# A change to a kernel

A Trainium2 kernel in Tile for eight cores. Each change is traced through the code before it is run; then its result is given, and at the end why.

## The inputs

From the reference program:

~~~python
D_MODEL = 1024
BATCH = 1
SEQ = 512
DEPTH = 2
HY_WIDTH = D_MODEL // 4
HY_GROUPS = 4
ATT_WIDTH = D_MODEL // 2
ATT_HEADS = 4
ATT_HEAD_DIM = ATT_WIDTH // (2 * ATT_HEADS)
POOL_WINDOWS = (2, 4, 8, 16)
POOL_WIDTH = D_MODEL - HY_WIDTH - ATT_WIDTH
POOL_GROUP = POOL_WIDTH // len(POOL_WINDOWS)
IN_WIDTH = 3 * HY_WIDTH + 3 * ATT_WIDTH + POOL_WIDTH
ROPE_THETA = 500000.0
ROPE_DIM = ATT_HEAD_DIM // 4
Q_BLOCK = 128
HY_EMB = 33
HY_BANDS = (HY_EMB - 1) // 2
HY_FILTER_HIDDEN = 64
HY_DECAY_TARGET = 1e-2
HY_FAST_DECAY = 0.3
HY_SLOW_DECAY = 1.5
HY_SHIFT = 0.0
N_GROUPS = 4
EXPERTS_PER_GROUP = 4
N_EXPERTS = N_GROUPS * EXPERTS_PER_GROUP
TOP_K_IN_GROUP = 2
D_EXPERT = 256
PLE_DIM = 256
LN_EPS = 1e-5
RMS_EPS = 1e-5
DN_ALPHA = (2 * DEPTH) ** 0.25
DN_BETA = (8 * DEPTH) ** -0.25
kernel_name = 'hybrid_hyena_diffattn_pool_hmoe_encoder'
~~~

The reference program's inputs, by name, type and shape, before any split over the cores:

~~~text
x: bfloat16 [1, 512, 1024]
p: bfloat16 [2, 1, 512, 256]
ln0_g: bfloat16 [1024]
ln0_b: bfloat16 [1024]
w_in: bfloat16 [2, 1024, 2560]
hy_conv_w: bfloat16 [2, 3, 768]
hy_conv_b: bfloat16 [2, 768]
hy_fw1: bfloat16 [2, 33, 64]
hy_fb1: bfloat16 [2, 64]
hy_freq1: bfloat16 [2, 64]
hy_fw2: bfloat16 [2, 64, 64]
hy_fb2: bfloat16 [2, 64]
hy_freq2: bfloat16 [2, 64]
hy_fw3: bfloat16 [2, 64, 512]
hy_bias: bfloat16 [2, 256]
att_lq1: bfloat16 [2, 64]
att_lk1: bfloat16 [2, 64]
att_lq2: bfloat16 [2, 64]
att_lk2: bfloat16 [2, 64]
att_subln_g: bfloat16 [2, 128]
pool_w: bfloat16 [2, 4, 64, 64]
pool_b: bfloat16 [2, 4, 64]
pool_scale: bfloat16 [2, 256]
w_out: bfloat16 [2, 1024, 1024]
ln1_g: bfloat16 [2, 1024]
ln1_b: bfloat16 [2, 1024]
moe_wgc: bfloat16 [2, 1024, 4]
moe_bgc: bfloat16 [2, 4]
moe_wgf: bfloat16 [2, 1024, 16]
moe_bgf: bfloat16 [2, 16]
moe_w1: bfloat16 [2, 16, 1024, 256]
moe_w3: bfloat16 [2, 16, 1024, 256]
moe_w2: bfloat16 [2, 16, 256, 1024]
ple_wg: bfloat16 [2, 1024, 1024]
ple_bg: bfloat16 [2, 1024]
ple_wp: bfloat16 [2, 256, 1024]
ln2_g: bfloat16 [2, 1024]
ln2_b: bfloat16 [2, 1024]
~~~

## The kernel

This version passes the check below. Parts that the changes do not touch are left out, as marked.

~~~python
import math
import ml_dtypes
import numpy as np
import concourse.bass as bass
from concourse import mybir
BF = mybir.dt.bfloat16
I32 = mybir.dt.int32
ET = mybir.EngineType
F32 = mybir.dt.float32
ALU = mybir.AluOpType
ACT = mybir.ActivationFunctionType
AX = mybir.AxisListType
RG = [list(range(8))]
# ... lines 14 to 28 left out
def _consts():
    n = 512
    i = np.arange(n, dtype=np.float64)
    th = np.pi / n * np.outer(i + 0.5, i + 0.5)
    cs = np.concatenate([np.cos(th), np.sin(th)], axis=1)
    cs = cs.reshape(4, 128, 1024).transpose(1, 0, 2).reshape(128, 4096)
    t = np.linspace(0.0, 1.0, n)
    wpos = 2.0 * math.pi * i / n
    bands = np.linspace(1e-4, 15, 16)
    zT = np.concatenate(
        [t[None], np.cos(wpos[None] * bands[:, None]), -np.sin(wpos[None] * bands[:, None])], axis=0
    ).astype(np.float32)
    dmax, dmin = math.log(1e-2) / 0.3, math.log(1e-2) / 1.5
    deltas = np.linspace(dmin, dmax, 256)
    wf = np.exp(-t[:, None] * np.abs(deltas)[None, :])
    wb = wf.copy()
    wb[0] = 0.0
    win = np.zeros((8, 128, 4, 64), np.float32)
    for r in range(8):
        both = np.concatenate([wf[:, 32 * r : 32 * r + 32], wb[:, 32 * r : 32 * r + 32]], axis=1)
        win[r] = both.reshape(4, 128, 64).transpose(1, 0, 2)
    win = win.reshape(8 * 128, 256)
    phi = np.pi * (i + 0.5) / 1024.0
    ph = np.stack([np.cos(phi), np.sin(phi)], axis=1) / 512.0
    ph = ph.reshape(4, 128, 2).transpose(1, 0, 2).reshape(128, 8)
    pair = np.zeros((128, 128))
    for p in range(128):
        pair[p, p % 64] = 0.5
        pair[p, p % 64 + 64] = 0.5
    slot = np.broadcast_to(np.arange(64) - 1024.0, (128, 64))
    f32c = np.concatenate([pair, ph, slot], axis=1).astype(np.float32)
    band = np.zeros((4, 512, 512))
    pos = np.arange(512)
    for g, w in enumerate((2, 4, 8, 16)):
        lo = np.clip(pos - w // 2, 0, 511)
        hi = np.clip(pos + w // 2 - 1, 0, 511)
        for tt in range(512):
            band[g, lo[tt] : hi[tt] + 1, tt] = 1.0 / (hi[tt] - lo[tt] + 1)
            band[g, tt, tt] -= 1.0
    bandc = np.zeros((4, 128, 4, 160))
# ... lines 69 to 72 left out
    ident = np.eye(128)
    rot = np.zeros((128, 128))
    for b in (0, 64):
        for m in range(8):
# ... lines 77 to 85 stand in the diff
    cosT, sinT = np.ones((128, 512)), np.zeros((128, 512))
    for b in (0, 64):
        cosT[b : b + 16], sinT[b : b + 16] = np.cos(ang), np.sin(ang)
    ropeq = []
    for c in range(2):
        own = (np.arange(512) % 64) // 32 == c
        ropeq.append(np.concatenate([cosT[:, own], sinT[:, own]], axis=1) * 0.125)
    ropeq = np.concatenate(ropeq, axis=0)
    bfc = np.concatenate([ident, rot, tri, cosT, sinT], axis=1)
    b16 = lambda a: np.ascontiguousarray(a).astype(ml_dtypes.bfloat16)
    return b16(cs), zT, win, f32c, b16(bandc), b16(bfc), b16(ropeq)
def kernel(tc, ins, outs):
    from contextlib import ExitStack
    with ExitStack() as st:
        st.enter_context(tc.manual_schedule())
        _body(tc, ins, outs, st)
def _body(tc, ins, outs, st):
    nc = tc.nc
    V, S, G, T, D = nc.vector, nc.scalar, nc.gpsimd, nc.tensor, nc.sync
    cpool = st.enter_context(tc.sbuf_pool(name="cpool", bufs=1))
    wpool = st.enter_context(tc.sbuf_pool(name="wpool", bufs=1))
    work = st.enter_context(tc.sbuf_pool(name="work", bufs=1))
    rot3 = st.enter_context(tc.sbuf_pool(name="rot3", bufs=2))
    hpool = st.enter_context(tc.sbuf_pool(name="hpool", bufs=1))
# ... lines 110 to 112 left out
    def ps(dt=F32):
        return pp.tile([128, 512 if dt == F32 else 1024], dt, name="ps", tag="ps")
# ... lines 115 to 120 left out
    bfc_d = nc.inline_tensor(bfc_n, name="c_bfc")
    rope_d = nc.inline_tensor(rope_n, name="c_rope")
    Q = D.dma_start
    xt = work.tile([128, 512], BF, name="xt")
    for h in range(2):
        Q(out=xt[64 * h : 64 * h + 64, :], in_=ins["x"][0][:, 512 * h : 512 * h + 512])
    f32c = cpool.tile([128, 200], F32, name="f32c")
    Q(out=f32c[:], in_=f32_d[:, :])
    lngb = cpool.tile([128, 10, 512], BF, name="lngb")
    for j, nm in enumerate(("ln0_g", "ln0_b")):
        for h in range(2):
            Q(out=lngb[64 * h : 64 * h + 64, j, :], in_=ins[nm][512 * h : 512 * h + 512].partition_broadcast(64))
    dpid = D.partition_id()
    spid = S.partition_id() % 2
    bfc = cpool.tile([128, 1536], BF, name="bfc")
    Q(out=bfc[:, 0:512], in_=bfc_d[:, 0:512])
    ident, rotm = bfc[:, 0:128], bfc[:, 128:256]
    tri = bfc[:, 256:384]
    cosT, sinT = bfc[:, 512:1024], bfc[:, 1024:1536]
    pairm, phase = f32c[:, 0:128], f32c[:, 128:136].rearrange("p (a c) -> p a c", a=4)
    slots = f32c[:, 136:200]
    onesf = cpool.tile([128, 128], F32, name="onesf")
    G.memset(onesf[:], 1.0)
    onesm = cpool.tile([128, 128], BF, name="onesm")
    G.memset(onesm[:], 1.0)
    epsc = cpool.tile([128, 2], F32, name="epsc")
    G.memset(epsc[:, 0:1], 1e-6)
    G.memset(epsc[:, 1:2], 1e-5)
    LNEXP, EXPT = "natural_log_exp_and_others", "exp_and_others"
# ... lines 150 to 155 stand in the diff
    def par(name, shape, dt=BF):
        return cpool.tile(shape, dt, name=name)
    P_ = G.dma_start
# ... lines 159 to 163 left out
    for j, nm in enumerate(("hy_fb1", "hy_freq1", "hy_fb2", "hy_freq2")):
        P_(out=fcol[:, j : j + 1], in_=ins[nm][:, :].flatten().unsqueeze(1))
    fw2 = pre.tile([128, 128], BF, name="fw2")
    G.memset(fw2[:], 0.0)
# ... lines 168 to 170 left out
    G.memset(fw3[:], 0.0)
    ropeq = cpool.tile([128, 512], BF, name="ropeq")
    W = [{}, {}]
    def wt(nm, l, shape):
        W[l][nm] = wpool.tile(shape, BF, name=f"{nm}{l}", tag=nm)
        return W[l][nm]
    def load_in(l, dep=None):
        wi = ins["w_in"][l].rearrange("(k p) n -> p k n", p=128)
        qk, hy, vpw = wt("qk", l, [128, 8, 256]), wt("hy", l, [128, 8, 96]), wt("vp", l, [128, 8, 192])
        if dep is not None:
            G.tensor_copy(out=qk[:, :, 0:1], in_=dep)
        Q(out=qk[:, :, 128:256], in_=wi[:, :, bass.ds((dpid // 2) * 128 + 1280, 128)])
        for j in range(3):
            Q(out=hy[:, :, 32 * j : 32 * j + 32], in_=wi[:, :, bass.ds(dpid * 32 + 256 * j, 32)])
    def load_in2(l):
        wi = ins["w_in"][l].rearrange("(k p) n -> p k n", p=128)
        qk, vpw = W[l]["qk"], W[l]["vp"]
# ... lines 188 to 221 left out
        G.tensor_copy(out=cstab[:, :, 0:1], in_=dep[:, 0:4])
# ... lines 223 to 235 left out
    def load_wout(l, sel=range(6), dep=None):
        if sel.start == 0:
            W[l]["out"] = wpool.tile([128, 8, 1024], BF, name=f"out{l}", tag="out")
# ... lines 239 to 250 left out
    def load_w2(l, dep=None):
        W[l]["w2"] = t_ = wpool.tile([128, 2, 2, 1024], BF, name=f"w2{l}", tag="w2")
# ... lines 253 to 262 left out
    def load_router(l):
        wr = wt("wr", l, [128, 8, 20])
        Q(out=wr[:, :, 0:4], in_=ins["moe_wgc"][l].rearrange("(k p) n -> p k n", p=128))
        Q(out=wr[:, :, 4:20], in_=ins["moe_wgf"][l].rearrange("(k p) n -> p k n", p=128))
    def load_gate(l, ks, dep=None):
        if ks.start == 0:
            W[l]["wg"] = wpool.tile([128, 8, 1024], BF, name=f"wg{l}", tag="wg")
        wg = W[l]["wg"]
        if dep is not None:
            G.tensor_copy(out=wg[:, ks, 0:1], in_=dep)
        src = ins["ple_wg"][l].rearrange("(k p) n -> p k n", p=128)
        for k in range(ks.start, ks.stop, 2):
            Q(out=wg[:, k : k + 2, :], in_=src[:, k : k + 2, :])
    def load_experts(l, e, dep=None):
        if e == 0:
            for nm in ("w1", "w3"):
                W[l][nm] = wpool.tile([128, 2, 8, 256], BF, name=f"{nm}{l}", tag=nm)
# ... lines 280 to 284 left out
    rb = par("rb", [1, 2, 20])
    pbg = [None, None]
    def load_pbg(l):
        pbg[l] = wpool.tile([1, 1024], BF, name=f"pbg{l}", tag="pbg")
        Q(out=pbg[l][:], in_=ins["ple_bg"][l : l + 1, :])
    def load_ln(l):
        for j, nm in enumerate(("ln1_g", "ln1_b", "ln2_g", "ln2_b")):
            for h in range(2):
                Q(
                    out=lngb[64 * h : 64 * h + 64, 2 + j + 4 * l, :],
                    in_=ins[nm][l, 512 * h : 512 * h + 512].partition_broadcast(64),
                )
    def load_rest():
# ... lines 298 to 302 left out
        Q(out=rb[:, :, 0:4], in_=ins["moe_bgc"][:, :].unsqueeze(0))
        Q(out=rb[:, :, 4:20], in_=ins["moe_bgf"][:, :].unsqueeze(0))
        load_pbg(0)
        load_router(0)
        load_gate(0, slice(0, 4))
    send2 = cpool.tile([128, 8, 8, 32], BF, name="send2")
    ysb2 = [cpool.tile([128, 1024], BF, name=f"ysb2_{i}") for i in range(2)]
    def late_params():
# ... lines 311 to 341 stand in the diff
            V.scalar_tensor_tensor(
                out=hb[:, cs], in0=t1[:, cs], scalar=rs[:, 1:2], in1=lngb[:, gi + 1, cs], op0=ALU.mult, op1=ALU.add
            )
        return hb, t1, rs
    def finish_residual(hf):
        hi, lo, f = hf
        V.scalar_tensor_tensor(out=lo[:], in0=f[:], scalar=ALPHA, in1=hi[:], op0=ALU.mult, op1=ALU.subtract)
    def residual(t1, rs, gi, late=False):
        hf = f2k.tile([128, 512], F32, name="lnhf", tag="f2k")
        V.scalar_tensor_tensor(
            out=hf[:], in0=t1[:], scalar=rs[:, 1:2], in1=lngb[:, gi + 1, :], op0=ALU.mult, op1=ALU.add
        )
        hi = work.tile([128, 512], BF, name="rhi")
        S.mul(out=hi[:], in_=hf[:], mul=ALPHA)
        lo = work.tile([128, 512], BF, name="rlo")
# ... lines 357 to 373 stand in the diff
                o = 256 * c + 128 * j
# ... lines 375 to 397 stand in the diff
    F["frs"] = frs = pre.tile([128, 4], F32, name="frs")
    def filt0():
        F["p1"] = p1 = ps()
        T.matmul(p1[:], lhsT=F["fw1f"][:], rhs=zT[:], start=True, stop=True)
    def filt_prep():
        S.copy(out=F["fw1f"][:], in_=fw1[:].rearrange("p l h -> p (l h)"))
        for j in (0, 2):
            S.copy(out=fcf[:, j : j + 1], in_=fcol[:, j : j + 1])
            S.mul(out=frs[:, j : j + 1], in_=fcol[:, j + 1 : j + 2], mul=1.0 / (2 * math.pi))
        F["fw2f"] = pre.tile([128, 128], F32, name="fw2f")
    def sin_of(pst, jb, nm, dt):
        a = f2k.tile([128, 512], F32, name="sa", tag="f2k")
        V.tensor_scalar(
            out=a[:], in0=pst[:], scalar1=F["fcf"][:, jb : jb + 1], scalar2=F["frs"][:, jb : jb + 1],
            op0=ALU.add, op1=ALU.mult,
        )
        r = f2k.tile([128, 512], F32, name="sr", tag="f2k")
        V.tensor_scalar(out=r[:], in0=a[:], scalar1=MAGIC, scalar2=None, op0=ALU.add)
        V.scalar_tensor_tensor(out=a[:], in0=r[:], scalar=MAGIC, in1=a[:], op0=ALU.subtract, op1=ALU.subtract)
        o = f2k.tile([128, 512], dt, name=nm, tag="f2k")
        S.activation(out=o[:], in_=a[:], func=ACT.Sin, scale=-2 * math.pi)
# ... lines 419 to 421 left out
    def filt2():
        p2 = ps()
# ... lines 424 to 439 left out
        S.copy(out=hwb[:].rearrange("p a c -> p (a c)"), in_=hw[:].rearrange("p a l c -> p (a l c)"))
# ... lines 441 to 471 left out
        S.activation(out=nr[:], in_=nr[:], func=ACT.Ln, bias=epsc[:, 0:1])
        S.activation(out=nr[:], in_=nr[:], func=ACT.Exp, scale=-0.5)
# ... lines 474 to 496 left out
        G.tensor_scalar(out=hbs[:], in0=hbias[:], scalar1=1.0 / 512.0, scalar2=None, op0=ALU.mult)
        V.tensor_tensor(out=ta[:], in0=sm[:, 0], in1=cph, op=ALU.mult)
        G.tensor_tensor(out=tb[:], in0=sm[:, 1], in1=sph, op=ALU.mult)
        V.tensor_tensor(out=tc_[:], in0=df[:, 0], in1=sph, op=ALU.mult)
        G.tensor_tensor(out=td[:], in0=df[:, 1], in1=cph, op=ALU.mult)
        V.tensor_tensor(out=ta[:], in0=ta[:], in1=tb[:], op=ALU.add)
        V.tensor_tensor(out=ta[:], in0=ta[:], in1=nrb, op=ALU.mult)
        G.tensor_tensor(out=tc_[:], in0=tc_[:], in1=td[:], op=ALU.subtract)
# ... lines 505 to 508 left out
        G.tensor_tensor(out=KAB[:, :, 1].rearrange("p l j n -> p j l n"), in0=tc_[:], in1=nrb, op=ALU.mult)
# ... lines 510 to 513 left out
    def params():
        G.tensor_copy(out=plf[:], in_=plb[:])
        lqp = pre.tile([128, 2, 128], F32, name="lqp")
        G.tensor_tensor(out=lqp[:], in0=lqk[:, 0:4:2, :], in1=lqk[:, 1:4:2, :], op=ALU.mult)
        lqs = pre.tile([128, 4], F32, name="lqs")
        V.tensor_reduce(out=lqs[:], in_=lqp[:].rearrange("p a (l c) -> p (a l) c", l=2), axis=AX.X, op=ALU.add)
        lqe = pre.tile([128, 4], F32, name="lqe")
        S.activation(out=lqe[:], in_=lqs[:], func=ACT.Exp)
        for l in range(2):
            li = 0.8 - 0.6 * math.exp(-0.3 * l)
            V.tensor_tensor(out=lamt[:, l : l + 1], in0=lqe[:, 2 + l : 3 + l], in1=lqe[:, l : l + 1], op=ALU.subtract)
            V.tensor_scalar(out=lamt[:, l : l + 1], in0=lamt[:, l : l + 1], scalar1=-li, scalar2=None, op0=ALU.add)
            V.tensor_scalar(out=subf[:, l : l + 1], in0=subg[:, l : l + 1], scalar1=1.0 - li, scalar2=None, op0=ALU.mult)
    pT = cpool.tile([128, 2, 128], BF, name="pT")
    def p_transpose():
        pst = ps(BF)
        for c in range(2):
            T.transpose(out=pst[:, 128 * c : 128 * c + 128], in_=pin[:, 128 * c : 128 * c + 128], identity=ident)
        S.copy(out=pT[:].rearrange("p c t -> p (c t)"), in_=pst[:, 0:256])
    def ple_proj(l):
        pq = ps()
        for h in range(2):
            for c in range(2):
                T.matmul(
# ... lines 538 to 549 stand in the diff
    S.copy(out=F["fw2f"][:], in_=fw2[:])
    filt1()
    filt2()
    for l in range(2):
        w = W[l]
        first = l == 0
# ... lines 556 to 571 stand in the diff
            in_=pq[:].rearrange("p (r c t) -> p r c t", r=8, c=2)[:, :, bass.ds(spid, 1), :],
        )
        prk = ps()
        T.matmul(prk[:], lhsT=rotm, rhs=kb[:], start=True, stop=True)
        prq = ps()
        T.matmul(prq[:, 0:256], lhsT=rotm, rhs=qb[:], start=True, stop=True)
        q1 = work.tile([128, 256], BF, name="q1")
        V.tensor_tensor(out=q1[:], in0=qb[:], in1=ropeq[:, 0:256], op=ALU.mult)
        vp = work.tile([128, 4, 192], BF, name="vp")
        def vproj(a2):
            pv = ps()
            for b in range(2):
# ... lines 584 to 590 stand in the diff
        if first:
            table(LNEXP)
        k2, kr, q2, qr = kb, k1, qb, q1
        V.tensor_tensor(out=k2[:], in0=prk[:], in1=sinT, op=ALU.mult)
        V.tensor_tensor(out=kr[:], in0=k1[:], in1=k2[:], op=ALU.add)
        if first:
# ... lines 597 to 603 stand in the diff
            V.tensor_copy(out=cwf[:, :, 0:3], in_=cw[:].rearrange("p (l t) -> p l t", l=2))
            V.tensor_copy(out=cwf[:, :, 3], in_=cb[:])
        uc = f2k.tile([96, 512], F32, name="uc", tag="f2k")
        S.activation(out=uc[:], in_=phy[0:96, :], func=ACT.Identity, scale=cwf[:, l, 1:2], bias=cwf[:, l, 3:4])
# ... lines 608 to 611 left out
        for i in range(2):
            for c in range(2):
                pss[i, c] = ps()
# ... lines 615 to 618 left out
        def softmax(i, c):
            n = 2 * i + c
            mx = work.tile([128, 1], F32, name=f"mx{n}")
            V.tensor_reduce(out=mx[:], in_=pss[i, c][:], axis=AX.X, op=ALU.max, negate=True)
            pes[i, c] = work.tile([128, 512], BF, name=f"pe{n}")
            S.activation(out=pes[i, c][:], in_=pss[i, c][:], func=ACT.Exp, bias=mx[:], accum_out=smes[:, n : n + 1])
# ... lines 625 to 631 left out
            df = work.tile([128, 512], BF, name="adf")
# ... lines 633 to 683 left out
        V.tensor_copy(out=ub[:, 511:512], in_=uc[:, 511:512])
# ... lines 685 to 688 left out
        for a in range(4):
            lo, hi = max(0, 128 * a - 16), min(512, 128 * a + 144)
            T.matmul(
                pz[0:64, lo:hi], lhsT=vp[:, a, 128:192], rhs=band[:, a, 0 : hi - lo], start=a == 0, stop=a == 3,
                skip_group_check=True,
            )
        if first:
# ... lines 696 to 698 left out
        warm(2)
# ... lines 700 to 702 left out
        V.tensor_copy(out=x1s[:], in_=put3[:, :, 32:64])
        vv = work.tile([128, 4, 32], BF, name="vv")
        V.tensor_tensor(out=vv[:], in0=put3[:, :, 64:96], in1=x1s[:], op=ALU.mult)
        att_e(0)
        pV = ps()
# ... lines 708 to 715 left out
        softmax(1, 1)
        att_v(0)
        zp = work.tile([64, 512], BF, name="zp")
# ... lines 719 to 725 stand in the diff
        ka = KAB[:, l, 0].rearrange("p j n -> p (j n)").unsqueeze(1).to_broadcast([128, 2, 128])
        kb_ = KAB[:, l, 1].rearrange("p j n -> p (j n)").unsqueeze(1).to_broadcast([128, 2, 128])
        V.tensor_tensor(out=ya[:], in0=pVa, in1=ka, op=ALU.mult)
        V.tensor_tensor(out=yb[:], in0=pVa, in1=kb_, op=ALU.mult)
        yf = work.tile([128, 2, 128], BF, name="yf")
        V.tensor_tensor(out=yf[:, 0, :], in0=ya[:, 0, :], in1=yb[:, 1, :], op=ALU.add)
        V.tensor_tensor(out=yf[:, 1, :], in0=ya[:, 1, :], in1=yb[:, 0, :], op=ALU.subtract)
        py = ps()
# ... lines 734 to 745 left out
        pz2 = ps()
# ... lines 747 to 750 left out
        V.tensor_scalar(
            out=ypl[:], in0=pz2[0:32, :], scalar1=plf[:, l, 0:1], scalar2=plf[:, l, 1:2], op0=ALU.add, op1=ALU.mult
# ... lines 753 to 756 left out
        V.tensor_tensor(out=yhy[:], in0=py[0:32, :], in1=ub[0:32, :], op=ALU.mult)
        att_n(1)
        if first:
# ... lines 760 to 762 left out
        rh = work.tile([128, 2, 64], BF, name="rh")
        with tc.collective(replica_groups=RG, shared_outs=[ra[:], rp[:], rh[:]], sems=3) as cc:
            pat = "R (p b) (S t) -> S (R p) b t"
# ... lines 766 to 778 stand in the diff
        dep = rp[:, 0, 0:8].unsqueeze(2)
        if first:
            table(EXPT)
            load_gate(0, slice(4, 8), rp[:, 0, 0:4].unsqueeze(2))
            load_experts(0, 0)
            load_experts(0, 1)
# ... lines 785 to 849 stand in the diff
            V.tensor_tensor(
                out=PP[q][:], in0=slots[:, 32 * q : 32 * q + 32].unsqueeze(1).to_broadcast(full),
                in1=ppos[:, 0:8].unsqueeze(2).to_broadcast(full), op=ALU.is_equal,
            )
        one_hot(0)
        cnt = work.tile([1, 1], F32, name="cnt")
        V.tensor_reduce(out=cnt[:], in_=ppos[0:1, 8:16], axis=AX.X, op=ALU.max)
# ... lines 857 to 863 stand in the diff
                pd = ps()
                for i in range(2):
                    k = 2 * b + i
                    h, j = k // 4, k % 4
                    T.matmul(
                        pd[:, 256 * i : 256 * i + 256], lhsT=hb[64 * h : 64 * h + 64, 128 * j : 128 * j + 128],
                        rhs=PP[q][64 * h : 64 * h + 64].rearrange("p s t -> p (s t)"), start=True, stop=True,
                    )
                o_ = dst[:].rearrange("p s k t -> p k s t")[:, 2 * b : 2 * b + 2]
                i_ = pd[:].rearrange("p (k s t) -> p k s t", k=2, s=8)
                if engs[b] == "V":
                    V.tensor_copy(out=o_, in_=i_)
                else:
                    S.copy(out=o_, in_=i_)
        def disp_gates(q):
            pg = ps()
            for c in range(16):
                T.matmul(
# ... lines 882 to 890 stand in the diff
            G.tensor_copy(out=Pps[q][:], in_=PP[q][0:64].rearrange("p s (i t) -> p i s t", i=2))
        def transpose_p():
            ptt = ps(BF)
            for q in range(2):
                for i in range(2):
                    o = 128 * q + 64 * i
                    T.transpose(
                        out=ptt[:, o : o + 64], in_=Pps[q][:, i].rearrange("p s t -> p (s t)"), identity=ident[0:64, 0:64]
# ... lines 899 to 905 stand in the diff
        pat = "R p S k t -> S p R k t"
# ... lines 907 to 928 stand in the diff
        )
        with tc.If(ov != 0):
            disp(1, send2, "VVVV")
        with tc.collective(replica_groups=RG, shared_outs=[recvg[:], recv2[:]], sems=2) as cc:
            i1 = cc.remote_dma_broadcast_einops(recvg[:], sendg[:], remote_sem=cc.sems[0], rearrange=pat)
# ... lines 934 to 941 stand in the diff
        yple = work.tile([128, 512], BF, name="yple", tag="zp")
        V.scalar_tensor_tensor(out=yple[:], in0=tg[:], scalar=1.0, in1=ppl[:], op0=ALU.add, op1=ALU.mult)
        if l == 0:
# ... lines 945 to 952 stand in the diff
                        pac[:, 256 * c : 256 * c + 256].rearrange("p (r t) -> p r t", r=8),
                        lhsT=w[nm][:, e, k, 128 * m : 128 * m + 128], rhs=src[:, :, k, :],
                        start=k == 0, stop=k == 7,
                    )
            th = f2k.tile([128, 256], F32, name="th", tag="f2k")
            S.activation(out=th[:], in_=pac[:, 0:256], func=ACT.Tanh, scale=0.5)
            u2 = rot3.tile([128, 256], BF, name="u2")
            V.tensor_tensor(
                out=u2[:].rearrange("p (r t) -> p r t", r=8), in0=pac[:, 256:512].rearrange("p (r t) -> p r t", r=8),
                in1=gts[:, :, e, :], op=ALU.mult,
            )
            u1 = rot3.tile([128, 256], BF, name="u1")
            V.scalar_tensor_tensor(
                out=u1[:], in0=th[:], scalar=1.0, in1=pac[:, 0:256], op0=ALU.add, op1=ALU.mult
            )
            V.tensor_tensor(
                out=act[:, e, m, :].rearrange("p (i r t) -> p r i t", i=2, r=8),
                in0=u2[:].rearrange("p (r i t) -> p r i t", i=2, r=8),
                in1=u1[:].rearrange("p (r i t) -> p r i t", i=2, r=8), op=ALU.mult,
            )
        def down(act, pys, ns):
            for (i, h), pyo in pys.items():
                for n_ in ns:
                    e, m = n_ // 2, n_ % 2
                    T.matmul(
                        pyo[:], lhsT=act[:, e, m, 128 * i : 128 * i + 128],
                        rhs=w["w2"][:, e, m, 512 * h : 512 * h + 512], start=n_ == 0, stop=n_ == 3,
                    )
        def down_out(pys, i, ysb):
            V.tensor_copy(out=ysb[:, 0:512], in_=pys[i, 0][:])
# ... lines 983 to 1005 stand in the diff
        rmo2 = work.tile([128, 2, 1024], BF, name="rmo2")
        pat = "R (S t) d -> S (R t) d"
        rmo = [work.tile([128, 1024], BF, name=f"rmo_{i}") for i in range(2)]
        with tc.collective(
            replica_groups=RG, shared_outs=[rmo2[:]] + [r[:] for r in rmo], sems=4
        ) as cc:
# ... lines 1012 to 1024 stand in the diff
            for i in range(2):
                cc.wait_inc(cc.sems[2 + i], inc, acquire=[rmo[i][:]])
        if l == 0:
# ... lines 1028 to 1039 stand in the diff
            load_wout(1, range(2, 6), hTall[:, 0:4, 0:1])
            load_ln(1)
            load_ple(1)
            load_router(1)
            load_pbg(1)
            load_gate(1, slice(0, 8))
            load_experts(1, 0)
# ... lines 1047 to 1060 stand in the diff
~~~

## The check

Each version is built for the chip and then run in the instruction-level simulator with its race detector on. The run must end, and the outputs must be finite and agree with the reference within bounds. A version can fail by a data race, a semaphore race, a deadlock, NaN or inf, wrong values, a read of memory that it has not written, or a refusal by the build. The simulator fills memory that was never written with NaN and refuses most reads of bytes that still belong to an earlier tile. Tile gives a tile its slot at its first write; tiles of one tag take their slots in the order in which the code first writes them, while other ready work may be reordered; a deadlock over slots is found when the kernel is built. The race detector takes semaphore waits and drains, with what follows from them, as order. Queue order serves between TensorE's matmuls and transposes, except in the row-tile case below; on another engine it does not order a compute instruction's write after an earlier compute instruction's read, whatever the distance. It also counts as data races, when nothing orders them, two engines on one PSUM bank and 32-partition quadrant, reads included; two matmuls from different row tiles of one tiling mode into one bank and quadrant; and two Pool instructions in which different Q7 cores both read or both write the same 16 partitions, the cores being counted from each operand's start partition. A wait on an engine's compute instruction covers its earlier compute instructions. Most reads of SBUF or PSUM bytes last written under another tensor's name are refused, padding included.

## Change 1, to the kernel above

~~~diff
--- before.py
+++ after.py
@@ -77,9 +77,9 @@
             rot[b + m + 8, b + m] = -1.0
             rot[b + m, b + m + 8] = 1.0
     tri = np.zeros((128, 256))
-    for a in range(128):
+    for a in range(64):
         for b in range(128):
-            tri[a, b] = float(a // 64 == b // 64 and a < b) - 1024.0 * (a == b)
+            tri[a, b] = float(a < b % 64) - 1024.0 * (a == b % 64)
     inv = 500000.0 ** (-np.arange(0, 16, 2, dtype=np.float32) / 16)
     ang = (np.arange(512, dtype=np.float32)[:, None] * inv[None, :]).astype(np.float32)
     ang = np.concatenate([ang, ang], axis=1).T
@@ -150,6 +150,9 @@
     table = S.preload_act_table_set
     mhalf = cpool.tile([128, 1], F32, name="mhalf")
     G.memset(mhalf[:], -0.5)
+    sgn = cpool.tile([128, 2], F32, name="sgn")
+    G.memset(sgn[:, 0:1], 1.0)
+    G.memset(sgn[:, 1:2], -1.0)
     eps2 = cpool.tile([1, 2], F32, name="eps2")
     G.memset(eps2[:, 0:1], 0.0)
     G.memset(eps2[:, 1:2], 1e-5)
@@ -311,31 +314,36 @@
         G.memset(send2[:], 0.0)
         for i in range(2):
             G.memset(ysb2[i][:], 0.0)
-    def layer_norm(v, gi, mid=None):
-        bst = rot3.tile([128, 6], F32, name="bst")
-        V.bn_stats(out=bst[:], in_=v[:])
+    def layer_norm(vs, gi, mid=None, fill=0):
+        bst = rot3.tile([128, 2, 6], F32, name="bst")
+        for c in range(2):
+            V.bn_stats(out=bst[:, c, :], in_=vs[c])
         mv = rot3.tile([128, 2], F32, name="mv")
         V.bn_aggr(out=mv[:], in_=bst[:])
         V.scalar_tensor_tensor(
             out=mv[:, 1:2], in0=mv[:, 0:1], scalar=mv[:, 0:1], in1=mv[:, 1:2], op0=ALU.mult, op1=ALU.add
         )
-        pst = ps()
-        T.matmul(pst[:, 0:2], lhsT=onesf[0:1, :], rhs=eps2[:], start=True, stop=False)
-        T.matmul(pst[:, 0:2], lhsT=pairm, rhs=mv[:], start=False, stop=True)
+        if fill:
+            warm(fill)
+        pmean, psq = ps(), ps()
+        T.matmul(psq[:, 0:1], lhsT=onesf[0:1, :], rhs=eps2[:, 1:2], start=True, stop=False)
+        T.matmul(pmean[:, 0:1], lhsT=pairm, rhs=mv[:, 0:1], start=True, stop=True)
+        T.matmul(psq[:, 0:1], lhsT=pairm, rhs=mv[:, 1:2], start=False, stop=True)
         if mid is not None:
             mid()
         ms = rot3.tile([128, 2], F32, name="ms")
-        V.tensor_copy(out=ms[:], in_=pst[:, 0:2])
+        V.tensor_tensor(out=ms[:], in0=pmean[:, 0:1].to_broadcast([128, 2]), in1=sgn[:], op=ALU.mult)
         rs = rot3.tile([128, 2], F32, name="rs")
         V.scalar_tensor_tensor(
-            out=rs[:, 0:1], in0=ms[:, 0:1], scalar=ms[:, 0:1], in1=ms[:, 1:2], op0=ALU.mult, op1=ALU.subtract
-        )
-        V.tensor_scalar(out=rs[:, 0:1], in0=rs[:, 0:1], scalar1=-1.0, scalar2=1e-5, op0=ALU.mult, op1=ALU.max)
-        G.tensor_tensor(out=rs[:, 1:2], in0=rs[:, 0:1], in1=mhalf[:], op=ALU.pow)
+            out=rs[:, 0:1], in0=ms[:, 0:1], scalar=ms[:, 1:2], in1=psq[:, 0:1], op0=ALU.mult, op1=ALU.add
+        )
+        G.tensor_scalar(out=rs[:, 1:2], in0=rs[:, 0:1], scalar1=1e-5, scalar2=-0.5, op0=ALU.max, op1=ALU.pow)
         t1 = f2k.tile([128, 512], F32, name="lnt", tag="f2k")
-        V.scalar_tensor_tensor(
-            out=t1[:], in0=v[:], scalar=ms[:, 0:1], in1=lngb[:, gi, :], op0=ALU.subtract, op1=ALU.mult
-        )
+        for c in range(2):
+            cs = slice(256 * c, 256 * c + 256)
+            V.scalar_tensor_tensor(
+                out=t1[:, cs], in0=vs[c], scalar=ms[:, 0:1], in1=lngb[:, gi, cs], op0=ALU.subtract, op1=ALU.mult
+            )
         hb = rot3.tile([128, 512], BF, name="lnhb")
         for c in range(2):
             cs = slice(256 * c, 256 * c + 256)
@@ -357,17 +365,18 @@
         if not late:
             finish_residual((hi, lo, hf))
         return hi, lo, hf
-    def add_residual(acc, hf):
+    def add_residual(accs, hf):
         parts_ = hf[0:2] + hf[3:]
         for h in range(2):
             for n_, part in enumerate(parts_):
-                T.matmul(
-                    acc[64 * h : 64 * h + 64, :], lhsT=ident[:, 64 * h : 64 * h + 64], rhs=part[:],
-                    start=n_ == 0, stop=False, skip_group_check=True,
-                )
+                for c in range(2):
+                    T.matmul(
+                        accs[c][64 * h : 64 * h + 64, 0:256], lhsT=ident[:, 64 * h : 64 * h + 64],
+                        rhs=part[:, 256 * c : 256 * c + 256], start=n_ == 0, stop=False, skip_group_check=True,
+                    )
     def transpose_h(hb, nm, both=False):
         hl = rot3.tile([128, 8, 64], BF, name=nm, tag="hTl")
-        dst = hl[:].rearrange("p (h j) t -> p j h t", h=2)
+        dst = hl[:].rearrange("p (c h j) t -> p c j h t", c=2, h=2)
         for c in range(2):
             pst = ps(BF)
             for j in range(2):
@@ -375,23 +384,27 @@
                 T.transpose(out=pst[:, 128 * j : 128 * j + 128], in_=hb[:, o : o + 128], identity=ident)
             src = pst[:, 0:256].rearrange("p (j h t) -> p j h t", j=2, h=2)
             if c == 0 or both:
-                S.copy(out=dst[:, 2 * c : 2 * c + 2], in_=src)
+                S.copy(out=dst[:, c], in_=src)
             else:
-                V.tensor_copy(out=dst[:, 2 * c : 2 * c + 2], in_=src)
+                V.tensor_copy(out=dst[:, c], in_=src)
         return hl
     def gather_h(hl, nm):
         hall = hpool.tile([128, 8, 8, 64], BF, name=nm, tag="hall")
-        with tc.collective(replica_groups=RG, shared_outs=[hall[:]], sems=1) as cc:
-            inc = cc.remote_dma_broadcast_einops(
-                hall[:], hl[:], remote_sem=cc.sems[0], repeat="R p k t -> S p k R t"
-            )
-            cc.wait_inc(cc.sems[0], inc, acquire=[hall[:]])
+        with tc.collective(replica_groups=RG, shared_outs=[hall[:]], sems=2) as cc:
+            for c in range(2):
+                ks = slice(4 * c, 4 * c + 4)
+                inc = cc.remote_dma_broadcast_einops(
+                    hall[:, ks], hl[:, ks, :], remote_sem=cc.sems[c], repeat="R p k t -> S p k R t"
+                )
+            for c in range(2):
+                cc.wait_inc(cc.sems[c], inc, acquire=[hall[:, 4 * c : 4 * c + 4]])
         return hall[:].rearrange("p k r t -> p k (r t)")
     def warm(n):
         pw = ps()
         for _ in range(n):
             T.matmul(pw[:], lhsT=ident, rhs=bfc[:, 0:512], start=True, stop=True)
     MAGIC = 12582912.0
+    KORD = [4 * h + 2 * c + j for c in range(2) for h in range(2) for j in range(2)]
     F = {}
     F["fw1f"] = pre.tile([33, 128], F32, name="fw1f")
     F["fcf"] = fcf = pre.tile([128, 4], F32, name="fcf")
@@ -538,12 +551,10 @@
                     pq[64 * h : 64 * h + 64, :], lhsT=pT[:, c, 64 * l : 64 * l + 64],
                     rhs=W[l]["wp"][:, c, 512 * h : 512 * h + 512], start=c == 0, stop=c == 1, skip_group_check=True,
                 )
-        ppl = work.tile([128, 512], BF, name="ppl", tag="adf")
-        S.mul(out=ppl[:], in_=pq[:], mul=0.5)
-        return ppl
+        S.mul(out=W[l]["ppl"][:], in_=pq[:], mul=0.5)
     table("trig_and_small")
     filt_prep()
-    hb, t1, rs = layer_norm(xt, 0, filt0)
+    hb, t1, rs = layer_norm((xt[:, 0:256], xt[:, 256:512]), 0, filt0)
     hTl = transpose_h(hb, "hTl_in", both=True)
     hTall = gather_h(hTl, "hTall_in")
     dep0 = hTall[:, :, 0:1]
@@ -556,16 +567,18 @@
         if first:
             load_mid(dep0)
             load_rest()
-        pk = ps()
-        for k in range(8):
-            T.matmul(pk[:], lhsT=w["qk"][:, k, 128:256], rhs=hTall[:, k, :], start=k == 0, stop=k == 7)
+            hf = residual(t1, rs, 0)
+        pk, pq = ps(), ps()
+        for c in range(2):
+            for acc, o in ((pk, 128), (pq, 0)):
+                for n_ in range(4 * c, 4 * c + 4):
+                    T.matmul(
+                        acc[:], lhsT=w["qk"][:, KORD[n_], o : o + 128], rhs=hTall[:, n_, :], start=n_ == 0, stop=n_ == 7
+                    )
         kb = work.tile([128, 512], BF, name="kb")
         S.copy(out=kb[:], in_=pk[:])
         k1 = work.tile([128, 512], BF, name="k1")
         V.tensor_tensor(out=k1[:], in0=kb[:], in1=cosT, op=ALU.mult)
-        pq = ps()
-        for k in range(8):
-            T.matmul(pq[:], lhsT=w["qk"][:, k, 0:128], rhs=hTall[:, k, :], start=k == 0, stop=k == 7)
         qb = work.tile([128, 256], BF, name="qb")
         S.copy(
             out=qb[:].rearrange("p (r o t) -> p r o t", r=8, o=1),
@@ -584,7 +597,8 @@
                 a = 2 * a2 + b
                 for k in range(8):
                     T.matmul(
-                        pv[:, 192 * b : 192 * b + 192], lhsT=hTall[:, k, 128 * a : 128 * a + 128], rhs=w["vp"][:, k, :],
+                        pv[:, 192 * b : 192 * b + 192], lhsT=hTall[:, k, 128 * a : 128 * a + 128],
+                        rhs=w["vp"][:, KORD[k], :],
                         start=k == 0, stop=k == 7,
                     )
             S.copy(out=vp[:, 2 * a2 : 2 * a2 + 2, :], in_=pv[:, 0:384].rearrange("p (b n) -> p b n", b=2))
@@ -597,7 +611,7 @@
             filt3()
         phy = ps()
         for k in range(8):
-            T.matmul(phy[0:96, :], lhsT=w["hy"][:, k, :], rhs=hTall[:, k, :], start=k == 0, stop=k == 7)
+            T.matmul(phy[0:96, :], lhsT=w["hy"][:, KORD[k], :], rhs=hTall[:, k, :], start=k == 0, stop=k == 7)
         V.tensor_tensor(out=q2[:], in0=prq[:, 0:256], in1=ropeq[:, 256:512], op=ALU.mult)
         V.tensor_tensor(out=qr[:], in0=q1[:], in1=q2[:], op=ALU.add)
         if first:
@@ -719,7 +733,8 @@
         S.copy(out=zp[:], in_=pz[0:64, :])
         if first:
             filt4c()
-            warm(8)
+            p_transpose()
+        warm(6)
         pVa = pV[:, 0:256].rearrange("p (c m) -> p c m", c=2)
         ya = work.tile([128, 2, 128], F32, name="ya")
         yb = work.tile([128, 2, 128], F32, name="yb")
@@ -766,13 +781,9 @@
             i1 = cc.remote_dma_broadcast_einops(rp[:], ypl[:], remote_sem=cc.sems[0], rearrange=pat, sizes={"b": 2})
             i2 = cc.remote_dma_broadcast_einops(rh[:], yhy[:], remote_sem=cc.sems[1], rearrange=pat, sizes={"b": 2})
             i3 = cc.remote_dma_broadcast_einops(ra[:], yat[:], remote_sem=cc.sems[2], rearrange="R p (S t) -> S p R t")
-            if first:
-                hf = residual(t1, rs, 0)
-            pm = ps()
+            warm(6)
+            pm = [ps(), ps()]
             add_residual(pm, hf)
-            if first:
-                p_transpose()
-            ppl = ple_proj(l)
             cc.wait_inc(cc.sems[0], i1, acquire=[rp[:]])
             cc.wait_inc(cc.sems[1], i2, acquire=[rh[:]])
             cc.wait_inc(cc.sems[2], i3, acquire=[ra[:]])
@@ -785,65 +796,64 @@
         else:
             load_experts(1, 1, dep)
             load_w2(1)
+        ppl = w["ppl"] = work.tile([128, 512], BF, name="ppl", tag="adf")
         raf = ra[:].rearrange("p r t -> p (r t)")
         lhs = [rh[:, 0, :], rh[:, 1, :]] + [raf[:, 64 * j : 64 * j + 64] for j in range(4)] + [rp[:, 0, :], rp[:, 1, :]]
-        order = [6, 7, 0, 1, 2, 3, 4, 5]
-        for n_, kt in enumerate(order):
-            for h in range(2):
-                T.matmul(
-                    pm[64 * h : 64 * h + 64, :], lhsT=lhs[kt], rhs=w["out"][:, kt, 512 * h : 512 * h + 512],
-                    start=False, stop=n_ == 7, skip_group_check=True,
-                )
-        hb, t1, rs = layer_norm(pm, 2 + 4 * l)
+        for kts in ((6, 7, 0, 1), (2, 3, 4, 5)):
+            for c in range(2):
+                for kt in kts:
+                    for h in range(2):
+                        o = 512 * h + 256 * c
+                        T.matmul(
+                            pm[c][64 * h : 64 * h + 64, 0:256], lhsT=lhs[kt], rhs=w["out"][:, kt, o : o + 256],
+                            start=False, stop=kt == 5, skip_group_check=True,
+                        )
+        def fill_ln():
+            ple_proj(l)
+            warm(3)
+        hb, t1, rs = layer_norm([p_[:, 0:256] for p_ in pm], 2 + 4 * l, fill_ln, 3)
         hTl = transpose_h(hb, f"hTl{l}")
         pr = ps()
-        for h in range(2):
-            for k in range(8):
-                T.matmul(
-                    pr[64 * h : 64 * h + 64, 0:20], lhsT=hTl[:, k, :], rhs=w["wr"][:, k, :], start=k == 0, stop=False,
-                    skip_group_check=True,
-                )
-            T.matmul(
-                pr[64 * h : 64 * h + 64, 0:20], lhsT=onesm[0:1, 0:64], rhs=rb[:, l, :], start=False, stop=True,
-                skip_group_check=True,
-            )
+        for k in range(8):
+            T.matmul(pr[0:64, 0:20], lhsT=hTl[:, k, :], rhs=w["wr"][:, KORD[k], :], start=k == 0, stop=False)
+        T.matmul(pr[0:64, 0:20], lhsT=onesm[0:1, 0:64], rhs=rb[:, l, :], start=False, stop=True)
         pgl = ps()
         gate_mm = []
         for h in range(2):
             for k in range(9):
                 lhsT = hTl[:, k, :] if k < 8 else onesm[0:1, 0:64]
-                rhs = (w["wg"][:, k, :] if k < 8 else pbg[l][:, :])[:, 512 * h : 512 * h + 512]
+                rhs = (w["wg"][:, KORD[k], :] if k < 8 else pbg[l][:, :])[:, 512 * h : 512 * h + 512]
                 gate_mm.append((pgl[64 * h : 64 * h + 64, :], lhsT, rhs, k == 0, k == 8))
         def gate(n):
             for o_, lhsT, rhs, st_, sp_ in gate_mm[:n]:
                 T.matmul(o_, lhsT=lhsT, rhs=rhs, start=st_, stop=sp_, skip_group_check=True)
             del gate_mm[:n]
         gate(3)
-        lg5 = pr[:, 0:20].rearrange("p (g e) -> p g e", g=5)
-        mx5 = work.tile([128, 5], F32, name="mx5")
+        lg5 = pr[0:64, 0:20].rearrange("p (g e) -> p g e", g=5)
+        mx5 = work.tile([64, 5], F32, name="mx5")
         V.tensor_reduce(out=mx5[:], in_=lg5, axis=AX.X, op=ALU.max)
-        le = work.tile([128, 5, 4], F32, name="le")
-        V.tensor_tensor(out=le[:], in0=lg5, in1=mx5[:].unsqueeze(2).to_broadcast([128, 5, 4]), op=ALU.subtract)
-        ee = work.tile([128, 5, 4], F32, name="ee")
+        le = work.tile([64, 5, 4], F32, name="le")
+        V.tensor_tensor(out=le[:], in0=lg5, in1=mx5[:].unsqueeze(2).to_broadcast([64, 5, 4]), op=ALU.subtract)
+        ee = work.tile([64, 5, 4], F32, name="ee")
         S.activation(out=ee[:], in_=le[:], func=ACT.Exp)
-        ltop = work.tile([128, 4, 5], F32, name="ltop")
+        ltop = work.tile([64, 4, 5], F32, name="ltop")
         V.tensor_scalar(
             out=ltop[:, :, 4], in0=le[:, 0, :], scalar1=0.0, scalar2=1e30, op0=ALU.is_lt, op1=ALU.mult
         )
         V.scalar_tensor_tensor(
             out=ltop[:, :, 0:4], in0=le[:, 1:5, :], scalar=0.0, in1=ee[:, 1:5, :], op0=ALU.is_lt, op1=ALU.mult
         )
-        e2 = work.tile([128, 5], F32, name="e2")
+        e2 = work.tile([64, 5], F32, name="e2")
         V.tensor_reduce(out=e2[:, 1:5], in_=ltop[:], axis=AX.X, op=ALU.max)
-        gt = work.tile([128, 4, 4], F32, name="gt")
-        V.tensor_tensor(out=gt[:], in0=ee[:, 1:5, :], in1=e2[:, 1:5].unsqueeze(2).to_broadcast([128, 4, 4]), op=ALU.is_ge)
-        mb = work.tile([128, 8], BF, name="mb")
+        gt = work.tile([64, 4, 4], F32, name="gt")
+        V.tensor_tensor(out=gt[:], in0=ee[:, 1:5, :], in1=e2[:, 1:5].unsqueeze(2).to_broadcast([64, 4, 4]), op=ALU.is_ge)
+        mb = work.tile([64, 8], BF, name="mb")
         V.tensor_reduce(
             out=mb[:], in_=gt[:].rearrange("p g e -> p (g e)").rearrange("p (s e) -> p s e", e=2), axis=AX.X, op=ALU.max
         )
         ppos = ps()
-        T.matmul(ppos[:, 0:8], lhsT=tri, rhs=mb[:], start=True, stop=True)
-        T.matmul(ppos[0:1, 8:16], lhsT=onesm[0:64, 0:1], rhs=mb[0:64, :], start=True, stop=True)
+        T.matmul(ppos[:, 0:8], lhsT=tri[0:64, :], rhs=mb[:], start=True, stop=True)
+        T.matmul(ppos[0:1, 8:16], lhsT=onesm[0:64, 0:1], rhs=mb[:], start=True, stop=True)
         full = [128, 8, 32]
         PP = [work.tile([128, 8, 32], BF, name=f"P{q}", tag=f"pe{q}") for q in range(2)]
         def one_hot(q):
@@ -857,7 +867,7 @@
         over = work.tile([1, 1], I32, name="over")
         V.tensor_scalar(out=over[:], in0=cnt[:], scalar1=32.5, scalar2=None, op0=ALU.is_gt)
         send = work.tile([128, 8, 8, 32], BF, name="send")
-        gtb = work.tile([128, 16], BF, name="gtb")
+        gtb = work.tile([64, 16], BF, name="gtb")
         sendg = work.tile([128, 8, 4, 32], BF, name="sendg")
         def disp(q, dst, engs):
             for b in range(4):
@@ -882,9 +892,12 @@
                     pg[:, 32 * c : 32 * c + 32], lhsT=gtb[0:64, c : c + 1].to_broadcast([64, 128]),
                     rhs=PP[q][0:64, c // 2, :], start=True, stop=True,
                 )
-            S.mul(
-                out=sendg[:, :, 2 * q : 2 * q + 2, :], in_=pg[:].rearrange("p (s e t) -> p s e t", s=8, e=2), mul=0.5
-            )
+            o_ = sendg[:, :, 2 * q : 2 * q + 2, :]
+            i_ = pg[:].rearrange("p (s e t) -> p s e t", s=8, e=2)
+            if q == 0:
+                S.mul(out=o_, in_=i_, mul=0.5)
+            else:
+                V.tensor_scalar(out=o_, in0=i_, scalar1=0.5, scalar2=None, op0=ALU.mult)
         PT = work.tile([128, 4, 64], BF, name="PT")
         Pps = [work.tile([64, 2, 8, 16], BF, name=f"Pp{q}", tag=("kb", "k1")[q]) for q in range(2)]
         def compact(q):
@@ -899,7 +912,7 @@
                     )
             S.copy(out=PT[:].rearrange("p i t -> p (i t)"), in_=ptt[:, 0:256])
         compact(0)
-        disp(0, send, "SVSV")
+        disp(0, send, "SVSS")
         recv = work.tile([128, 8, 8, 32], BF, name="recv")
         recv2 = work.tile([128, 8, 8, 32], BF, name="recv2")
         recvg = work.tile([128, 8, 4, 32], BF, name="recvg")
@@ -907,22 +920,23 @@
         with tc.collective(replica_groups=RG, shared_outs=[recv[:]], sems=1) as cc:
             i1 = cc.remote_dma_broadcast_einops(recv[:], send[:], remote_sem=cc.sems[0], rearrange=pat)
             cc.wait_inc(cc.sems[0], i1, acquire=[recv[:]])
-        one_hot(1)
-        compact(1)
         V.tensor_reduce(out=e2[:, 0:1], in_=ee[:, 0, :], axis=AX.X, op=ALU.add)
-        den = work.tile([128, 4], F32, name="den")
+        den = work.tile([64, 4], F32, name="den")
         V.tensor_scalar(
             out=den[:], in0=e2[:, 1:5], scalar1=1.0, scalar2=e2[:, 0:1], op0=ALU.add, op1=ALU.mult
         )
         V.tensor_tensor(out=gt[:], in0=gt[:], in1=ee[:, 1:5, :], op=ALU.mult)
         V.reciprocal(out=den[:], in_=den[:])
         V.tensor_tensor(
-            out=gtb[:].rearrange("p (g e) -> p g e", g=4), in0=gt[:], in1=den[:].unsqueeze(2).to_broadcast([128, 4, 4]),
+            out=gtb[:].rearrange("p (g e) -> p g e", g=4), in0=gt[:], in1=den[:].unsqueeze(2).to_broadcast([64, 4, 4]),
             op=ALU.mult,
         )
-        gate(6)
+        one_hot(1)
+        compact(1)
+        gate(15)
         disp_gates(0)
         disp_gates(1)
+        transpose_p()
         ov = nc.values_load(
             over[0:1, 0:1], engines=[ET.PE, ET.DVE], min_val=0, max_val=1,
             skip_runtime_bounds_check_because="the value is the result of a comparison",
@@ -934,8 +948,6 @@
             i2 = cc.remote_dma_broadcast_einops(recv2[:], send2[:], remote_sem=cc.sems[1], rearrange=pat)
             cc.wait_inc(cc.sems[0], i1, acquire=[recvg[:]])
             cc.wait_inc(cc.sems[1], i2, acquire=[recv2[:]])
-        gate(9)
-        transpose_p()
         tg = f2k.tile([128, 512], F32, name="tg", tag="f2k")
         S.activation(out=tg[:], in_=pgl[:], func=ACT.Tanh, scale=0.5)
         hf = residual(t1, rs, 2 + 4 * l)
@@ -945,8 +957,8 @@
             load_w2(0, recvg[:, 0:4, 0, 0:1])
             load_in(1)
             load_in2(1)
-        def expert(src, gts, act, e, m):
-            pac = ps()
+        def expert(src, gts, act, e, m, pac=None):
+            pac = ps() if pac is None else pac
             for c, nm in enumerate(("w1", "w3")):
                 for k in range(8):
                     T.matmul(
@@ -983,23 +995,24 @@
             S.copy(out=ysb[:, 512:1024], in_=pys[i, 1][:])
         act = work.tile([128, 2, 2, 256], BF, name="act")
         gts, gts2 = recvg[:, :, 0:2, :], recvg[:, :, 2:4, :]
-        expert(recv, gts, act, 0, 0)
-        expert(recv, gts, act, 0, 1)
         g2 = work.tile([1, 1], F32, name="g2")
         V.tensor_reduce(out=g2[:], in_=gts2[0:1], axis=AX.XYZ, op=ALU.max)
         over2 = work.tile([1, 1], I32, name="over2")
         V.tensor_scalar(out=over2[:], in0=g2[:], scalar1=0.0, scalar2=None, op0=ALU.is_gt)
-        expert(recv, gts, act, 1, 0)
+        expert(recv, gts, act, 0, 0)
+        expert(recv, gts, act, 0, 1)
         ov2 = nc.values_load(
             over2[0:1, 0:1], engines=[ET.PE, ET.DVE, ET.Activation], min_val=0, max_val=1,
             skip_runtime_bounds_check_because="the value is the result of a comparison",
         )
+        expert(recv, gts, act, 1, 0)
         with tc.If(ov2 != 0):
             act2 = work.tile([128, 2, 2, 256], BF, name="act2")
+            pbs = [ps() for _ in range(4)]
             for n_ in range(4):
-                expert(recv2, gts2, act2, n_ // 2, n_ % 2)
+                expert(recv2, gts2, act2, n_ // 2, n_ % 2, pbs[n_ % 2])
             for i in range(2):
-                pys = {(i, h): ps() for h in range(2)}
+                pys = {(i, h): pbs[2 + h] for h in range(2)}
                 down(act2, pys, range(4))
                 down_out(pys, i, ysb2[i])
         expert(recv, gts, act, 1, 1)
@@ -1012,13 +1025,14 @@
             for i in range(2):
                 inc = cc.remote_dma_broadcast_einops(rmo2[:, i, :], ysb2[i][:], remote_sem=cc.sems[i], rearrange=pat)
             pys = {(i, h): ps() for i in range(2) for h in range(2)}
-            down(act, pys, range(3))
-            down(act, pys, range(3, 4))
             for i in range(2):
+                py_i = {(i, h): pys[i, h] for h in range(2)}
+                down(act, py_i, range(3))
+                down(act, py_i, range(3, 4))
                 ysb = rot3.tile([128, 1024], BF, name="ysb")
-                down_out(pys, i, ysb)
+                down_out(py_i, i, ysb)
                 inc = cc.remote_dma_broadcast_einops(rmo[i][:], ysb[:], remote_sem=cc.sems[2 + i], rearrange=pat)
-            po2 = ps()
+            po2 = [ps(), ps()]
             add_residual(po2, hf + (yple,))
             for i in range(2):
                 cc.wait_inc(cc.sems[i], inc, acquire=[rmo2[:, i, :]])
@@ -1028,12 +1042,16 @@
             load_wout(1, range(0, 2), rmo[1][:, 0:2].unsqueeze(2))
         parts = [(2, rmo2[:, 0, :]), (3, rmo2[:, 1, :]), (0, rmo[0][:]), (1, rmo[1][:])]
         for n_, (q, src) in enumerate(parts):
-            for h in range(2):
-                T.matmul(
-                    po2[64 * h : 64 * h + 64, :], lhsT=PT[:, q, :], rhs=src[:, 512 * h : 512 * h + 512],
-                    start=False, stop=n_ == 3, skip_group_check=True,
-                )
-        hb, t1, rs = layer_norm(po2, 4 + 4 * l)
+            for c in range(2):
+                for h in range(2):
+                    o = 512 * h + 256 * c
+                    T.matmul(
+                        po2[c][64 * h : 64 * h + 64, 0:256], lhsT=PT[:, q, :], rhs=src[:, o : o + 256],
+                        start=False, stop=n_ == 3, skip_group_check=True,
+                    )
+        hb, t1, rs = layer_norm(
+            [p_[:, 0:256] for p_ in po2], 4 + 4 * l, lambda: warm(5 if l == 0 else 0), 3 if l == 0 else 0
+        )
         if l == 0:
             hTl = transpose_h(hb, "hTl_n")
             hTall = gather_h(hTl, "hTall_n")
@@ -1047,14 +1065,18 @@
             warm(9)
             hf = residual(t1, rs, 4)
         else:
-            oall = hpool.tile([128, 8, 512], BF, name="oall", tag="hall")
-            with tc.collective(replica_groups=RG, shared_outs=[oall[:]], sems=1) as cc:
-                inc = cc.remote_dma_broadcast_einops(
-                    oall[:], hb[:], remote_sem=cc.sems[0], repeat="R p f -> S p R f"
-                )
-                cc.wait_inc(cc.sems[0], inc, acquire=[oall[:]])
-            for h in range(2):
-                D.dma_start(
-                    out=outs[0][0].rearrange("(r t) d -> t r d", r=8)[:, :, 512 * h : 512 * h + 512],
-                    in_=oall[64 * h : 64 * h + 64, :, :],
-                )
+            oall = hpool.tile([128, 2, 8, 256], BF, name="oall", tag="hall")
+            with tc.collective(replica_groups=RG, shared_outs=[oall[:]], sems=2) as cc:
+                for c in range(2):
+                    inc = cc.remote_dma_broadcast_einops(
+                        oall[:, c], hb[:, 256 * c : 256 * c + 256], remote_sem=cc.sems[c], repeat="R p f -> S p R f"
+                    )
+                for c in range(2):
+                    cc.wait_inc(cc.sems[c], inc, acquire=[oall[:, c]])
+            for c in range(2):
+                for h, E in ((0, D), (1, S)):
+                    o = 512 * h + 256 * c
+                    E.dma_start(
+                        out=outs[0][0].rearrange("(r t) d -> t r d", r=8)[:, :, o : o + 256],
+                        in_=oall[64 * h : 64 * h + 64, c],
+                    )
~~~

### Trace

1. Hunks in order.
- `tri` has rows 0..63 only, with column index `b % 64`; new constant `sgn` [128,2] F32.
- `layer_norm` takes two 256-wide pieces, uses banks `pmean` and `psq`, a fused Pool `max`/`pow`, and optional warm matmuls.
- `add_residual` takes two accumulators; `transpose_h` orders chunks (c h j); `gather_h` uses two semaphores; `KORD` is new.
- `ple_proj` writes `W[l]["ppl"]`; `residual(t1, rs, 0)` moves up; `pk`/`pq` interleave; `KORD` enters the weight index of each product with `hTall` or `hTl`.
- `p_transpose` and warm matmuls move; the output projection is split in two banks; the router runs on 64 partitions.
- Gates move ahead of the collective; the overflow experts use four explicit banks; `down` runs per i; `po2` becomes two tiles; `oall` is [128,2,8,256] with two semaphores and stores on D and S.

2. Is the chunk permutation consistent? `dst = hl` as "p (c h j) t" stores at n = 4c+2h+j. The source is `hb[:, o : o + 128]` with o = 256c+128j, and its partition half h holds features 512h+o. The natural chunk is therefore 4h+2c+j. `KORD` lists 0,1,4,5,2,3,6,7. At n=0 it gives 0, at n=2 (c=0,h=1,j=0) 4, at n=7 it gives 7. Readers `pk`, `pq`, `vproj`, `phy`, router and gate all index the weight by `KORD` and the activation by n. The gate's k=8 takes `pbg` before `KORD[8]` can be evaluated. `disp` reads `hb` itself with k=4h+j, so it keeps natural order. `dst[:, c]` is [128,2,2,64], equal to `src`. The printed readers agree.

3. `gather_h`: each half sends `hl[:, ks, :]` [128,4,64] into `hall[:, ks]` [128,4,8,64] under its own `cc.sems[c]`. Both halves go out by the same `repeat` broadcast from all eight cores, so the last `inc` is right for both waits. Acquires cover chunks 0..3 and 4..7, together all of `shared_outs`. Separate semaphores mean neither wait can be met by the other half. `oall[:, c]` [128,8,256] with `hb[:, 256c:...]` follows the same form; its size is 2·8·256·2 = 8192 bytes, as `hall` has 8·8·64·2.

4. `layer_norm` arithmetic. `psq` = 1e-5 + paired mean of squares; `pmean` = paired mean. `ms` = (m, −m) by multiplying with `sgn`. Then `rs` = m·(−m) + psq = variance + 1e-5, followed by `max` 1e-5 and power −0.5. The old form negated afterwards and reached the same value. `bn_aggr` gets [128,2,6] with equal counts of 256. Does any Vector instruction read two PSUM tensors? `ms` reads `pmean` and SBUF `sgn`; `rs` has in0 and scalar in SBUF and in1 `psq`; `t1` reads `vs[c]` and SBUF `lngb`. Each has at most one, as the Trainium skill on PSUM requires. The Pool instruction touches only `rs` in SBUF.

5. Accumulation flags. `psq` opens with start=True and closes after the `pairm` matmul; `pmean` opens between them, but in another bank, so its clear cannot reach `psq`. The Trainium skill on PSUM says the clear covers one bank and the written quadrants. In `add_residual`, each `accs[c]` has start at n_=0 for h=0 (quadrants 0,1) and for h=1 (quadrants 2,3): separate regions. The later projection adds with start=False; kt runs 6,7,0,1,2,3,4,5 and stop falls on kt=5. Weight columns 512h+256c land in bank c, half h, which are exactly the columns `hb[:, cs]`. `po2` follows the same mapping with stop at n_=3.

6. Router on 64 partitions. `pr[0:64]` feeds `mx5`, `le`, `ee`, `gt`, `mb`, all 64 high. `ppos` = `tri[0:64, :]` against `mb`: output partition b gets the count of earlier a for token b%64, minus 1024 if chosen. Both halves receive the same numbers, so `one_hot` on 128 partitions still works. `gtb` [64,16] is only read as `gtb[0:64, ...]`, so no unwritten row is read. `den` and `e2` are 64 high too.

7. Gate count: 18 entries, `gate(3)` then `gate(15)`, none left; `tg` reads `pgl` after both. `transpose_p` runs after `compact(0)` and `compact(1)`, so both `Pps` are written. `disp_gates(1)` uses Vector on PSUM with an SBUF output, which is legal.

8. PSUM slots. Could the extra tiles lock up? With at most eight banks, `pm` two, `pw`, `pmean`, `psq`, `pq`, `pw` make seven around the normalisation. The `pw` tiles have no reader, and `t1` frees `pm` before the transposes, which need `hb`. Before the first `If`, `pgl` is the long holder; the `pg` and `ptt` readers sit outside the block, earlier on S and V. If slots were taken strictly in a ring, `ptt` would want `pgl`'s. The old order had the same number of tiles between `pgl` and the first `pd` in the `If`, with `gate(9)` after it, and would have locked; allocation is therefore from whatever is free. The second `If` needs four tiles instead of eight: `pbs[0..1]` alternate for n_=0..3, and `pbs[2..3]` are rewritten for i=1 after `down_out` reads i=0. Tracked dependencies order these.

9. `p_transpose` now sits where one warm tile stood: `pst` is freed by its `S.copy`, then `pw` follows. The attention tiles around it are partly left out; what is printed shows no holder that waits on later TensorE work. For l=1, `warm(0)` calls `ps()` and writes nothing, so no slot is taken and nothing reads it.

10. Moved residual. `hf` is set for l=0 before use, and for l=1 at the end of the first trip. `t1` is released earlier. `ppl` is created after the collective, written in `fill_ln` through `W[l]["ppl"]` with `w = W[l]`, and read by `yple` later; attention's `adf` tile is dead by then. `g2` reads `recvg` after its acquire.

11. Final stores: h=0 on D, h=1 on S, columns 512h+256c, [64,8,256] on both sides. All four quarters are covered once, after the acquires.

12. The riskiest new access is the permuted half-arrival of `hall`, closed by the `KORD` definition and `acquire=[hall[:, 4 * c : 4 * c + 4]]`. Slot pressure near left-out attention lines is the remaining doubt. The forecast is a pass.

Verdict before the run: it passes the check (chance of passing: 77 in 100).

### Result

The version was refused by the build.

~~~text
AssertionError: tensor_scalar on nc.gpsimd: op0=max and op1=pow must each be one of bypass, add, subtract, mult, max, min, is_equal, is_gt, is_ge, is_le, is_lt, the Pool engine's TENSOR_SCALAR op set (neuron-cc: NCC_IXCG966 "Instruction engine check failed (Pool)"; a bit-vector op pair is a Vector-engine-only form there, NCC_IBIR766). not_equal and the bit-vector ops run on nc.vector.tensor_scalar; divide, pow, mod and abs_max on neither engine's tensor_scalar
~~~

## Trying a fix

The message refuses one Pool instruction, a `tensor_scalar` on `nc.gpsimd` with `op0=max` and `op1=pow`. Only `pow` is at fault, since `max` is in the list that the message gives. The one printed line with this pair is `G.tensor_scalar(out=rs[:, 1:2], in0=rs[:, 0:1], scalar1=1e-5, scalar2=-0.5, op0=ALU.max, op1=ALU.pow)` in `layer_norm`, which the change put in place of a Vector `tensor_scalar` and a Pool `tensor_tensor` with `pow`. Step 4 checked its arithmetic and memory, not whether the form exists. Moving it to Vector would not help: the message allows `pow` on neither engine's `tensor_scalar`. A repair can clamp first and then take the power through the `tensor_tensor` form that the passing kernel used. The operand `mhalf` is still allocated and filled with -0.5. The other printed Pool `tensor_scalar`, for `hbs`, uses `mult` alone, so it needs no repair.

~~~diff
--- before.py
+++ after.py
@@ -338,5 +338,6 @@
             out=rs[:, 0:1], in0=ms[:, 0:1], scalar=ms[:, 1:2], in1=psq[:, 0:1], op0=ALU.mult, op1=ALU.add
         )
-        G.tensor_scalar(out=rs[:, 1:2], in0=rs[:, 0:1], scalar1=1e-5, scalar2=-0.5, op0=ALU.max, op1=ALU.pow)
+        V.tensor_scalar(out=rs[:, 0:1], in0=rs[:, 0:1], scalar1=1e-5, scalar2=None, op0=ALU.max)
+        G.tensor_tensor(out=rs[:, 1:2], in0=rs[:, 0:1], in1=mhalf[:], op=ALU.pow)
         t1 = f2k.tile([128, 512], F32, name="lnt", tag="f2k")
         for c in range(2):
~~~

`max` alone with `scalar2=None` is a plain Vector form, and the Pool `pow` against `mhalf` is the line that passed before. The values stay max(variance + 1e-5, 1e-5) to the power -0.5. No tile or bank is added. The build stopped at the first `layer_norm`, so later faults may have been hidden: the three-dimensional `bst` in `bn_aggr`, the slots around `warm` and the moved `p_transpose`, and the split collectives. These are the main doubt. Chance of passing: 72 in 100.

The patched version passed the check.

The run confirms that the refusal is gone and that the rest of the change passes with it; no hunk was tested alone, and the patched version was not run on a chip. The patch cures the fault and gives up only the fusion: clamp and power are two instructions again, with the clamp on Vector. By the message's list the clamp alone could also stand on Pool, since `max` is in it; that form was not run.

## Why change 1 failed

The build judges each op of a Pool `tensor_scalar` against that instruction's own set. The rule comes from the message. Before the change, the Vector `tensor_scalar` held only `mult` and `max`, and the power stood in a Pool `tensor_tensor`, a different instruction, which the build accepts.

On a chip. The build refuses this version, so no program exists and nothing reaches a chip.

The trace in hindsight. Step 4 closed legality with "The Pool instruction touches only `rs` in SBUF". That tests operand memory, not whether the instruction has the op. The diff showed the warning: the same hunk removes a Pool `tensor_tensor` with a tile `mhalf` filled with -0.5, the long way to give a constant exponent, and the printed passing code has no `pow` in any `tensor_scalar`.

Step 12 wrongly forecast a pass and placed the doubt in `hall` and PSUM slots, neither of which the build reported. The patched version keeps the `KORD` and half-arrival code and passes.

To carry over. When a change puts an op into a `tensor_scalar`, fused or alone, check it against the op set of that instruction on that engine; by the message `pow` is in neither Pool's nor Vector's: `pow` accepted in a Pool `tensor_tensor` says nothing for `tensor_scalar`. A constant kept in a tile, such as `mhalf`, is a reason to look.
